# A change to a kernel

A Trainium2 kernel in raw Bass. Each change is traced through the code before it is run; then its result is given, and at the end why.

## The inputs

From the reference program:

~~~python
D_MODEL = 1024
BATCH = 1
SEQ = 256
DEPTH = 2
GRID_W = 64
CTX_LEN = 256
N_MOD = 6
NORM_EPS = 1e-6
NEG_INF = -1e30
ROPE_BASE = 10000.0
Q_BLOCK = 128
A_HEAD_DIM = 64
A_HEADS = D_MODEL // (2 * A_HEAD_DIM)
A_WIDTH = A_HEADS * A_HEAD_DIM
WIN_ROWS_MAX = 8
WIN_COLS = 16
B_WIDTH = D_MODEL // 2
B_CONV = 31
C_WIDTH = D_MODEL // 2
C_CONV = 3
D_QK_DIM = 64
D_V_DIM = 2 * D_QK_DIM
D_HEADS = D_MODEL // (4 * D_QK_DIM)
D_QK_COLS = D_HEADS * 2 * D_QK_DIM
D_WIDTH = D_HEADS * D_V_DIM
EVEN_IN = 3 * A_WIDTH + 2 * B_WIDTH
EVEN_OUT = A_WIDTH + B_WIDTH
ODD_IN = 3 * C_WIDTH + 2 * D_QK_COLS + D_WIDTH
ODD_OUT = C_WIDTH + D_WIDTH
N_GROUPS = 4
EXPERTS_PER_GROUP = 8
N_EXPERTS = N_GROUPS * EXPERTS_PER_GROUP
TOP_K = 2
D_EXPERT = D_MODEL // 4
N_EVEN = (DEPTH + 1) // 2
N_ODD = DEPTH // 2
kernel_name = "hybrid_natten_conformer_shortconv_diffattn_hmoe_dit"
_drawn_inputs = setup_inputs
def setup_inputs(seed: int = 0) -> dict:
    key = jax.random.key(seed)
    ks = iter(jax.random.split(key, 32))
    def nrm(shape, scale):
        return jax.random.normal(next(ks), shape, jnp.float32) * scale
    return {
        "x": nrm((BATCH, SEQ, D_MODEL), 1.0),
        "c": nrm((BATCH, D_MODEL), 1.0),
        "ctx": nrm((BATCH, CTX_LEN, D_MODEL), 1.0),
        "c_ctx": nrm((D_MODEL,), 1.0),
        "w_mod": nrm((DEPTH, D_MODEL, N_MOD * D_MODEL), D_MODEL ** -0.5),
        "b_mod": nrm((DEPTH, N_MOD * D_MODEL), 0.02),
        "norm_mix": 1.0 + nrm((DEPTH, D_MODEL), 0.05),
        "norm_ffn": 1.0 + nrm((DEPTH, D_MODEL), 0.05),
        "norm_final": 1.0 + nrm((D_MODEL,), 0.05),
        "even_w_in": nrm((N_EVEN, D_MODEL, EVEN_IN), D_MODEL ** -0.5),
        "even_w_out": nrm((N_EVEN, EVEN_OUT, D_MODEL), EVEN_OUT ** -0.5),
        "even_rpb": nrm((N_EVEN, A_HEADS, 2 * WIN_ROWS_MAX - 1, 2 * WIN_COLS - 1), 0.02),
        "even_dw": nrm((N_EVEN, B_CONV, B_WIDTH), B_CONV ** -0.5),
        "even_dw_b": nrm((N_EVEN, B_WIDTH), 0.01),
        "even_ln_g": 1.0 + nrm((N_EVEN, B_WIDTH), 0.05),
        "even_ln_b": nrm((N_EVEN, B_WIDTH), 0.01),
        "odd_w_in": nrm((N_ODD, D_MODEL, ODD_IN), D_MODEL ** -0.5),
        "odd_w_out": nrm((N_ODD, ODD_OUT, D_MODEL), ODD_OUT ** -0.5),
        "odd_conv": nrm((N_ODD, C_CONV, C_WIDTH), C_CONV ** -0.5),
        "odd_lambda": nrm((N_ODD, 4, D_QK_DIM), 0.1),
        "odd_subln": 1.0 + nrm((N_ODD, D_V_DIM), 0.05),
        "moe_wg": nrm((DEPTH, D_MODEL, N_GROUPS), D_MODEL ** -0.5),
        "moe_bg": nrm((DEPTH, N_GROUPS), 0.01),
        "moe_we": nrm((DEPTH, D_MODEL, N_EXPERTS), D_MODEL ** -0.5),
        "moe_be": nrm((DEPTH, N_EXPERTS), 0.01),
        "moe_w1": nrm((DEPTH, N_EXPERTS, D_MODEL, D_EXPERT), D_MODEL ** -0.5),
        "moe_w3": nrm((DEPTH, N_EXPERTS, D_MODEL, D_EXPERT), D_MODEL ** -0.5),
        "moe_w2": nrm((DEPTH, N_EXPERTS, D_EXPERT, D_MODEL), D_EXPERT ** -0.5),
    }
def setup_inputs(seed=0):
    import zlib
    import numpy as np
    out = dict(_drawn_inputs(seed))
    spreads = {}
    factors = {'even_rpb': 3.094, 'odd_subln': 2.754}
    for name, (base, spread) in spreads.items():
        noise = np.random.default_rng([zlib.crc32(name.encode()), seed]).standard_normal(out[name].shape)
        drawn = base * np.exp(spread * noise) if base else spread * noise
        out[name] = jnp.asarray(drawn.astype(out[name].dtype))
    for name, factor in factors.items():
        out[name] = (out[name] * factor).astype(out[name].dtype)
    return out
~~~

## The kernel

This version passes the check below. Parts that the changes do not touch are left out, as marked.

~~~python
from contextlib import ExitStack
import numpy as np
import concourse.bass as bass
from concourse import mybir
F32 = mybir.dt.float32
I32 = mybir.dt.int32
F16 = mybir.dt.float16
ALU = mybir.AluOpType
ACT = mybir.ActivationFunctionType
AX = mybir.AxisListType
P = 128
D = 1024
SEQ = 256
CTX = 256
TOK = SEQ + CTX
NCH = D // P
# ... lines 17 to 19 left out
NEG = -1e30
# ... lines 21 to 23 left out
PAD = TAPS // 2
D_HEADS = 4
LAM_INIT = 0.8 - 0.6 * float(np.exp(-0.3))
GROUPS = 4
PER_GROUP = 8
EXPERTS = GROUPS * PER_GROUP
BLK = 256
# ... lines 31 to 38 left out
C_ID, C_TRI, C_ONE, C_PLACE, C_IOTA, C_VAL, C_POW, C_OFF = 0, 128, 256, 384, 416, 480, 496, 528
# ... lines 40 to 42 left out
LATENT, CONTEXT = 0, 1
def constants():
# ... lines 45 to 65 left out
    axis, half, f = (i % 64) // 32, (i % 32) // 16, i % 16
# ... lines 67 to 69 left out
TILE_ORDER = {4: (1, 0, 3, 2), 2: (1, 0)}
# ... lines 71 to 81 left out
NORM_ORDER = [(1, 0, 3, 2), (3, 2, 1, 0), (1, 0, 3, 2), (1, 0), (1, 0)]
# ... lines 83 to 85 left out
def psum_plan():
    jobs, placed = [], {}
    def add(name, who, wide=1, bank=None):
        jobs.append((name, who, wide))
        placed[name] = bank
    def late(l):
        for (t, h), bank in LATE_BANKS.items():
            add(("late", l, t, h), "dve", bank=bank)
    def transposed(k, *tiles):
        for t in tiles:
            for a in (0, 1):
                add(("hT", k, t, a), "act" if a else "dve")
# ... lines 98 to 100 left out
    def by_rows(l, *tiles):
        for t in tiles:
            for a in (0, 1):
                add(("h2", l, t, a), "act")
    def norm_and_logits(l, early):
        k = 1 + 2 * l
        add(("out", l, 0, 0), "dve")
        transposed(k, 1)
        for t in early:
            add(("lgT", l, t), "act")
        add(("out", l, 0, 1), "dve")
        add(("lgT", l, 1), "act")
        for t in early + (1,):
            add(("lg", l, t), "dve")
        by_rows(l, *(early + (1,))[:1])
        transposed(k, 0)
        by_rows(l, *early[1:])
# ... lines 118 to 123 stand in the diff
        add(("col", 0, v), "dve")
        add(("u", 0, 1 - v), "act")
    add(("g", 0, 0), "act")
    add(("shift rows",), "dve")
    add(("g", 0, 1), "act")
    add(("shift",), "dve")
# ... lines 130 to 195 left out
        if n >= 1:
            add(("DO", n - 1), "dve")
        conv_halves(n)
    add(("DO", 2 * D_HEADS - 1), "dve")
# ... lines 200 to 206 stand in the diff
    late(1)
    plan, drained, last_of_bank, at = {}, {"act": 0, "dve": 0}, {}, 0
    for n, (name, who, wide) in enumerate(jobs):
        if placed[name] is None:
# ... lines 211 to 264 left out
def trunk(nc, A):
# ... lines 266 to 269 left out
    with ctx:
        def sb(name, shape, dt=F32):
            return ctx.enter_context(nc.sbuf_tensor(name, shape, dt))
        def sem(name):
            return ctx.enter_context(nc.semaphore(name))
        X = sb("X", [P, 4, D])
        ring = sb("ring", [P, RING, SLOT])
        RH = sb("RH", [P, 4096])
        RT = sb("RT", [P, 4096])
# ... lines 279 to 285 left out
        WR = sb("WR", [P, NCH, 64])
        piece = sb("piece", [P, BLK])
        RB = sb("RB", [P, GROUPS + EXPERTS])
        RM = sb("RM", [P, 2288])
# ... lines 290 to 292 left out
        cols = sb("cols", [P, 4, 2, 2, 4, 2])
# ... lines 294 to 299 left out
        ident = const[:, C_ID:C_ID + P]
        ones = const[:, C_ONE:C_ONE + P]
        iota = const[:, C_IOTA:C_IOTA + CAP]
        H = RH[:, :].rearrange("p (t d) -> p t d", t=4)
# ... lines 304 to 308 left out
        hT = RT[:, :].rearrange("p (c t) -> p c t", c=NCH)
# ... lines 310 to 312 left out
        PROBS = [PR[:, :, :], G[:, 0, :].rearrange("p (h k) -> p h k", h=2), G[:, 1, :].rearrange("p (h k) -> p h k", h=2)]
# ... lines 314 to 318 left out
        Y = RAB[:, 2048:4096].rearrange("p (c t) -> p c t", c=4)
        DP = RAB[:, 2048:4096].rearrange("p (n k) -> p n k", n=4)
        Z = RM[:, :].rearrange("p (c s t) -> p c s t", c=4, s=2)
# ... lines 322 to 327 left out
        BIAS = BIASF[:, 0:1536].rearrange("p (h j k) -> p h j k", h=4, j=6)
# ... lines 329 to 361 left out
        rstd = small[:, 40:60].rearrange("p (k t) -> p k t", k=5)
# ... lines 363 to 381 left out
        def temp(at, *shape):
            n = int(np.prod(shape))
            names = "abcd"[:len(shape)]
            return RM[:, at:at + n].rearrange(f"p ({' '.join(names)}) -> p {' '.join(names)}",
                                              **{k: v for k, v in zip(names, shape)})
        logits = temp(0, 4, GROUPS + EXPERTS)
# ... lines 388 to 390 left out
        best, best_keys = temp(208, 4, 8), temp(240, 4, 8)
        choices, ranked = temp(272, 2, 4, EXPERTS), temp(528, 2, 4, EXPERTS)
        gcand, ghot = temp(912, 4, GROUPS), temp(928, 4, GROUPS)
        rarg = temp(960, 5, 4)
        rexp = temp(980, 5, 4)
        gmax, least, gsum = [temp(1000 + 4 * i, 4) for i in range(3)]
        rank_of = temp(1020, 8)
        count = temp(1032, EXPERTS)
# ... lines 399 to 404 stand in the diff
        rows_of = PR[:, 1, 0:256].bitcast(F16).rearrange("p (n v e) -> p n v e", n=8, v=2)
        psum_full = sem("psum_full")
        mod_summed = sem("mod_summed")
        act_drained = sem("act_drained")
# ... lines 409 to 440 left out
        x_updated = sem("x_updated")
        h_stored = sem("h_stored")
# ... lines 443 to 465 left out
        y_scaled = sem("y_scaled")
        stored = sem("stored")
        lam_sums, lam_exp, lam_ready = sem("lam_sums"), sem("lam_exp"), sem("lam_ready")
        o_squared = sem("o_squared")
# ... lines 470 to 475 stand in the diff
        tiles_of = {0: 4, 1: 2}
        tokens = [P * tiles_of[l] for l in (0, 1)]
        hrow = [nc.dram_tensor(f"hrow{l}", [2 * tokens[l], 512], F32).ap() for l in (0, 1)]
        gate_row = {(l, v): nc.dram_tensor(f"gate_row{l}{v}", [2, D], F32).ap() for l in (0, 1) for v in (2, 5)}
# ... lines 480 to 482 left out
        xu_mix = [8, 8 + 8 + 4]
        xu_moe = [8 + 8, 8 + 8 + 4 + 4]
        def hT_drained(eng, k):
            last = NORM_ORDER[k][-1]
            drained(eng, "hT", k, last, 0)
            drained(eng, "hT", k, last, 1)
# ... lines 489 to 493 left out
        def full(eng, *name):
            eng.wait_ge(psum_full, plan[name]["full"])
            return bank_of(name)
        def drained(eng, *name):
            job = plan[name]
            eng.wait_ge(act_drained if job["who"] == "act" else dve_drained, job["drained"])
# ... lines 500 to 509 left out
        def load_result_gate(eng):
            for half in (0, 1):
                eng.dma_start(GY[CAP * half:CAP * (half + 1), :],
                              gate_row[1, 5][0:1, 512 * half:512 * (half + 1)].broadcast_to([CAP, 512])).then_inc(ld_gate[1, 5], 16)
        def load_gate(eng, l, v):
            streams = (LATENT, CONTEXT)[:2 - l]
            eng.wait_ge(gate_stored[l, v], 16 * len(streams))
            for s in streams:
                eng.dma_start(G[:, s, :], gate_row[l, v][s:s + 1, :].broadcast_to([P, D])).then_inc(ld_gate[l, v], 16)
        def bias_row(eng, v):
            bias = A["b_mod"][1].rearrange("(v j n) -> v j n", j=4, n=BLK)
            for s in (LATENT, CONTEXT):
                eng.dma_start(modrow[s:P:32, v, :], bias[v]).then_inc(ld_bias1[v], 16)
# ... lines 523 to 530 left out
        def position_bias(eng, h):
            rpb = A["even_rpb"]
            rows, cols = rpb.shape[2:]
            for half, row in ((0, 5), (1, 4)):
                src = bass.AP(rpb.tensor, (h * rows + row) * cols + WIN_COLS - GRID_W,
                              [[1, GRID_W], [cols, 6], [1, GRID_W]])
                eng.dma_start(BIAS[64 * half:64 * half + 64, h % 4, :, :], src).then_inc(
                    ld_bias[h % 4], 16)
        def router_weights(eng, l):
            for a in (0, 1):
                half = slice(512 * a, 512 * (a + 1))
# ... lines 542 to 551 left out
            def step(ins, wait=True):
                count[0] += 1
                ins.then_inc(semaphore, 1)
                if wait:
                    eng.wait_ge(semaphore, count[0])
# ... lines 557 to 560 left out
        def _(sp):
# ... lines 562 to 576 left out
            def columns(w, b, rows="features"):
                w = w[:, b * BLK:(b + 1) * BLK]
                def halves(slot):
# ... lines 580 to 766 left out
        def _(pe):
            order = iter(plan)
            used = [0]
            def open_bank(*name):
                assert next(order) == name, name
                for before in plan[name]["before"]:
                    drained(pe, *before)
                return bank_of(name)
            def close(mm):
                mm.then_inc(psum_full, 1)
# ... lines 777 to 779 left out
            def freed(mm):
                if free_due[0]:
                    mm.then_inc(ring_free, free_due[0])
                    free_due[0] = 0
# ... lines 784 to 799 left out
            def modulation_of_sums(v):
                bank = open_bank("mod", 1, v)
                pe.wait_ge(mod_summed, NCH * (SUMMED.index(v) + 1))
# ... lines 803 to 807 left out
            def warm(name, n):
                for before in plan[name]["before"]:
                    drained(pe, *before)
                for _ in range(n):
                    pe.matmul(bank_of(name)[:, BLK:2 * BLK].rearrange("p (r n) -> p r n", r=2), ident,
                              ident.unsqueeze(1).broadcast_to([P, 2, P]), start=True, stop=True)
            def columns_of(l, v):
                bank = open_bank("col", l, v)
                if v in (1, 4):
                    pe.wait_ge(row_scale, 2 * l + (1 if v == 1 else 2))
                else:
                    drained(pe, "mod", l, v)
                pick = ident.rearrange("p (j k) -> p j k", j=4)[:, :, 0:2]
                for hf in (0, 1):
                    mm = pe.matmul(bank[:, 8 * hf:8 * hf + 8].rearrange("p (j s) -> p j s", j=4),
# ... lines 823 to 831 stand in the diff
                        freed(mm)
                    close(mm)
            def by_feature(bank, w, ft, moving, modulated=None, stream=None):
                for c in range(NCH):
                    if stream is not None and c % 2 == 0:
                        drained(pe, "xT", stream, c // 2)
                    if modulated is not None:
                        pe.wait_ge(hT_latent, NCH * modulated + c + 1)
                        pe.wait_ge(hT_context, NCH * modulated + c + 1)
# ... lines 841 to 853 left out
            def feature_logits(l, t):
                k = 1 + 2 * l
                for a in (0, 1):
                    drained(pe, "hT", k, t, a)
                pe.wait_ge(ld_router[l], 16 * 6)
                bank = open_bank("lgT", l, t)
                for c in range(NCH):
                    p = 64 * (c % 2)
                    mm = pe.matmul(bank[p:p + 64, 0:P], WR[:, c, :], hT[:, c, P * t:P * (t + 1)],
                                   start=(c < 2), stop=(c >= NCH - 2))
                    freed(mm)
                close(mm)
            def token_logits(l, t):
                bank = open_bank("lg", l, t)
                drained(pe, "lgT", l, t)
                n = GROUPS + EXPERTS
# ... lines 870 to 877 stand in the diff
                        freed(mm)
                    close(mm)
            def out_of(bank, source, chunks, w, t, h):
                for b in (2 * h, 2 * h + 1):
                    for c in chunks:
                        mm = pe.matmul(bank[:, BLK * (b % 2):BLK * (b % 2 + 1)], source[:, c % 4, P * t:P * (t + 1)], w[b][:, c, :],
                                       start=(c == 0 and b % 2 == 0), stop=(c == NCH - 1), skip_group_check=True)
                        freed(mm)
                return mm
            def norm_and_logits(l, early, half):
                k = 1 + 2 * l
                half(0)
                transpose_tile(k, 1)
                for t in early:
                    feature_logits(l, t)
                half(1)
                feature_logits(l, 1)
                for t in early + (1,):
                    token_logits(l, t)
                tile_rows(l, (early + (1,))[0])
                transpose_tile(k, 0)
                for t in early[1:]:
                    tile_rows(l, t)
                if not early:
                    warm(("lgT", l, 0), 3)
                feature_logits(l, 0)
                token_logits(l, 0)
                for t in (1, 0) if early else (0,):
                    tile_rows(l, t)
# ... lines 907 to 921 left out
            def slot_rows(l, part):
# ... lines 923 to 937 left out
                for b in range(n_blocks):
                    pe.wait_ge(slot_hot, before + b + 2)
                    vs = slice(0, 2) if b else slice(1, 2)
# ... lines 941 to 943 left out
                        mm.then_inc(slot_used, 1)
                close(mm)
            def before_ranks(l, bank):
                drained(pe, *[n for n in list(plan)[:plan["rank", l]["n"]] if plan[n]["bank"] == bank][-1])
# ... lines 948 to 960 stand in the diff
                pe.wait_ge(first_ready, 1)
                for j in range(4):
                    mm = pe.transpose(ps[:, turned_bank, P * j:P * (j + 1)], first_rows[:, j:512:4], ident)
                mm.then_inc(xT_full, 1)
# ... lines 965 to 1063 left out
                def step(i, q, count):
                    T(*job_after(i, q, 1))
                    Hd(i, q - 1)
                    U(i, q)
                    if isinstance(i, int) and (i, q) == (LAST_GROUP, 1):
                        pe.wait_ge(late_ready, l + 1)
                    more(i, q, count, behind_down=True)
                    used(i, q - 1, (2,))
# ... lines 1072 to 1290 left out
            def mixed_half(t, h):
                bank = open_bank("out", 0, t, h)
                out_of(bank, aT, range(4), w, t, h)
                close(out_of(bank, Y, range(4, NCH), w, t, h))
                if t == 0:
                    free(2)
# ... lines 1297 to 1360 left out
            pe.wait_ge(x_updated, xu_moe[0] - 5)
# ... lines 1362 to 1398 left out
            for g in (0, 1):
                bank = open_bank("DT", g)
                for n in range(4):
                    pe.wait_ge(o_scaled, 4 * g + n + 1)
                    mm = pe.transpose(bank[:, P * n:P * (n + 1)], OD[:, 4 * g + n, :], ident)
                close(mm)
            drained(pe, "DT", 1)
            def mixed_half(t, h):
                open_bank("out", 1, t, h)
                close(out_of(banks[t, h], dT, range(4, NCH), w, t, h))
                if t == 0:
# ... lines 1410 to 1417 stand in the diff
            slot_rows(1, 0)
            first_turned(1)
            slot_rows(1, 1)
            experts(1)
        @block.scalar
        def _(act):
# ... lines 1424 to 1429 left out
            def drain(out, bank, func=ACT.Copy, **kw):
                act.activation(out, bank, func, **kw).then_inc(act_drained, 1)
# ... lines 1432 to 1438 left out
            def first_norm_tile(t):
                act.wait_ge(ld_x if t < 2 else ld_ctx, 16)
                step(act.activation(H[:, t, :], X[:, t, :], ACT.Square, accum_out=sumsq[:, 0, t:t + 1]))
                act.activation(root[:, 0, t:t + 1], sumsq[:, 0, t:t + 1], ACT.Sqrt,
                               scale=1.0 / D, bias=eps).then_inc(norm_root, 1)
            def squares_of(l, t, h, after=False):
                T, part = tiles_of[l], sumsq_parts[:, l, t, :]
                k = 2 + 2 * l if after else 1 + 2 * l
                place = NORM_ORDER[k].index(t)
                act.wait_ge(x_updated, (xu_moe if after else xu_mix)[l] - 2 * T + 2 * place + h + 1)
                half = slice(512 * h, 512 * (h + 1))
                junk = back[t][:, D * h:D * h + 512] if after and t != 2 else H[:, t, half]
                step(act.activation(junk, X[:, t, half], ACT.Square, accum_out=part[:, h:h + 1]))
                if h == 0:
                    step(act.activation(part[:, 2:3], part[:, 0:1], ACT.Identity, scale=1.0 / D, bias=eps))
                else:
                    act.activation(root[:, k, t:t + 1], part[:, 1:2], ACT.Sqrt,
                                   scale=1.0 / D, bias=part[:, 2:3]).then_inc(norm_root, 1)
            def combine_pair(l, first):
                units = [(t, h) for t in TILE_ORDER[tiles_of[l]][first:first + 2] for h in (0, 1)]
                if first:
                    for t, h in units:
                        y = back[t][:, D * h:D * h + 512]
                        act.wait_ge(y_back[t][h], 16)
                        act.activation(y, y, ACT.Identity, scale=topw[:, t, 0:1]).then_inc(y_scaled, 1)
                for t, h in units:
                    squares_of(l, t, h, after=True)
            def stream_T(s):
                for i in (1, 3):
                    bank = full(act, "xT", s, i)
                    for r in (0, 1):
                        ins = act.activation(hT[:, 2 * i + r, SEQ * s:SEQ * (s + 1)], bank[:, SEQ * r:SEQ * (r + 1)], ACT.Identity,
                                             scale=cols[:, 2, 1, r, i, s:s + 1], bias=cols[:, 2, 0, r, i, s:s + 1])
                    ins.then_inc(act_drained, 1)
            def rows_reversed(x):
                return x.rearrange("p (r t) -> p r t", t=GRID_W)[:, :, ::-1]
            def transposed(k):
                for t in NORM_ORDER[k]:
                    bank = full(act, "hT", k, t, 1)
                    drain(hT[:, 4:8, P * t:P * (t + 1)], bank.rearrange("p (j t) -> p j t", j=4))
            def modulated(l, t):
                k, s = 1 + 2 * l, t // 2
                bank = full(act, "hT", k, t, 1)
                drained(act, "col", l, 3)
                drained(act, "col", l, 4)
                for j in range(4):
                    c = 4 + j
# ... lines 1486 to 1491 stand in the diff
            def tile_rows(l, t):
                for a in (0, 1):
                    drain(H[:, t, 512 * a:512 * (a + 1)], full(act, "h2", l, t, a))
                drained(act, "h2", l, t, 1)
                act.dma_start(hrow[l][2 * P * t:2 * P * (t + 1), :].rearrange("(p r) d -> p (r d)", r=2),
                              H[:, t, :]).then_inc(h_stored, 16)
            def norm_and_logits(l, early):
                squares_of(l, 0, 0)
                modulated(l, 1)
                for t in early + (1,):
                    feature_logits(l, t)
                squares_of(l, 0, 1)
                tile_rows(l, (early + (1,))[0])
                modulated(l, 0)
                for t in early[1:]:
                    tile_rows(l, t)
                feature_logits(l, 0)
                for t in (1, 0) if early else (0,):
                    tile_rows(l, t)
            def router_exps(l):
                act.wait_ge(router_max, l + 1)
                act.activation(rexp[:, :, :], rarg[:, :, :], ACT.Exp).then_inc(router_exp, 1)
# ... lines 1514 to 1596 left out
            for c in range(NCH):
                act.activation(hT[:, c, SEQ:TOK], hT[:, c, SEQ:TOK], ACT.Identity,
                               scale=cols[:, 0, 1, c % 2, c // 2, CONTEXT:CONTEXT + 1]).then_inc(hT_context, 1)
# ... lines 1600 to 1606 left out
            for c in range(NCH):
                if c == NCH - 1:
                    full(act, "u", 0, 1)
                act.activation(hT[:, c, SEQ:TOK], hT[:, c, SEQ:TOK], ACT.Identity,
                               bias=cols[:, 0, 0, c % 2, c // 2, CONTEXT:CONTEXT + 1]).then_inc(hT_context, 1)
            act.wait_ge(z_clear, 1)
            drained(act, "shift")
            for f in (0, 1):
                bank = full(act, "u", 0, f)
                for s in (LATENT, CONTEXT):
                    ins = act.activation(Z[:, f, s, PAD:PAD + SEQ], bank[:, SEQ * s:SEQ * (s + 1)], ACT.Identity,
                                         bias=first_shift[:, 2 * f + s:2 * f + s + 1])
                ins.then_inc(act_drained, 1)
            def exps(n):
# ... lines 1621 to 1623 left out
                for hh in (0, 1):
                    ins = act.activation(PROBS[n % 3][:, hh, keys], bank[:, hh, keys], ACT.Exp, bias=nmax[:, 2 * n + hh:2 * n + hh + 1],
# ... lines 1626 to 1681 left out
            drain(SD, full(act, "var"), ACT.Sqrt, scale=1.0 / 512, bias=eps)
            for ct in range(4):
                act.wait_ge(ln_scaled, ct + 1)
                act.activation(Y[:, ct, :], Y[:, ct, :], ACT.Silu, scale=chan[:, ct, 32:33],
                               bias=chan[:, ct, 33:34]).then_inc(b_ready, 1)
# ... lines 1687 to 1706 left out
            def diff_exps(n):
                act.wait_ge(max_ready, UNITS + n + 1)
                for m in (0, 1):
                    drain(DP[:, 2 * (n % 2) + m, :], ps[:, plan["DS", n, m]["bank"], :], ACT.Exp,
                          bias=nmax[:, 2 * n + m:2 * n + m + 1], accum_out=sums[:, 2 * (n % 4) + m:2 * (n % 4) + m + 1])
            def conv_halves(n):
                for what, b, ft in CONV_WITH[n]:
                    if what == "cc":
                        drain(CC[:, 2 * b + ft, :], full(act, what, b, ft)[:, 0:SEQ])
            for b in (0, 1):
                for f in (0, 1):
                    drain(DQ[:, 2 * b + f, :], full(act, "dq", b, f)[:, 0:SEQ], scale=64 ** -0.5)
            stream_T(CONTEXT)
            for b in (0, 1):
                for f in (0, 1):
                    drain(DK[:, 2 * b + f, :], full(act, "dk", b, f))
            for b in (0, 1):
                for f in (0, 1):
                    bank = full(act, "dv", b, f)
                    drain(V[:, 2 * f:2 * f + 2, BLK * b:BLK * (b + 1)], bank.rearrange("p (t n) -> p t n", t=2))
# ... lines 1727 to 1729 left out
            for n in range(2 * D_HEADS):
# ... lines 1731 to 1733 left out
                drain(DPT[n % 2], bank.rearrange("p (c t) -> p c t", c=2))
# ... lines 1735 to 1742 left out
            table(ACT.Sqrt)
            act.wait_ge(o_squared, 2 * D_HEADS)
            act.activation(droot, dss, ACT.Sqrt, scale=1.0 / P, bias=eps).then_inc(o_root, 1)
            for g in (0, 1):
# ... lines 1747 to 1753 stand in the diff
            combine_pair(1, 0)
            for i, t in enumerate(TILE_ORDER[2]):
                for h in (0, 1):
                    half = slice(512 * h, 512 * (h + 1))
                    act.wait_ge(final_ready, 2 * i + h + 1)
                    act.dma_start(A["out"][0, P * t:P * (t + 1), half], H[:, t, half]).then_inc(stored, 16)
        @block.vector
        def _(dve):
            step = chained(dve, dve_step)
            def done(ins):
                ins.then_inc(dve_drained, 1)
# ... lines 1765 to 1780 left out
            def summed(v):
                first, sums_of = at["mod1", v], row_sums[v]
                count = NCH * SUMMED.index(v)
                for c in range(NCH):
# ... lines 1785 to 1788 left out
                    if c == 0:
                        ins = dve.tensor_scalar(sums_of, w, weight_of_row, None, ALU.mult)
                    else:
                        dve.wait_ge(mod_summed, count + c)
                        ins = dve.scalar_tensor_tensor(out=sums_of, in0=w, scalar=weight_of_row, in1=sums_of,
                                                       op0=ALU.mult, op1=ALU.add)
                    ins.then_inc(mod_summed, 1)
            def normed_tile(k, t):
                dve.wait_ge(norm_root, h_before[k] + NORM_ORDER[k].index(t) + 1)
                step(dve.reciprocal(rstd[:, k, t:t + 1], root[:, k, t:t + 1]))
                dve.tensor_scalar(H[:, t, :], X[:, t, :], rstd[:, k, t:t + 1], None, ALU.mult).then_inc(x_normed, 1)
            def final_tile(t):
                dve.wait_ge(norm_root, h_before[4] + NORM_ORDER[4].index(t) + 1)
                step(dve.reciprocal(rstd[:, 4, t:t + 1], root[:, 4, t:t + 1]))
                dve.wait_ge(ld_final, 16)
                for h in (0, 1):
                    half = slice(512 * h, 512 * (h + 1))
                    dve.scalar_tensor_tensor(out=H[:, t, half], in0=X[:, t, half], scalar=rstd[:, 4, t:t + 1], in1=GF[:, half],
                                             op0=ALU.mult, op1=ALU.mult).then_inc(final_ready, 1)
            def transposed(k):
                for t in NORM_ORDER[k]:
                    bank = full(dve, "hT", k, t, 0)
                    done(dve.tensor_copy(hT[:, 0:4, P * t:P * (t + 1)], bank.rearrange("p (j t) -> p j t", j=4)))
            def modulated(l, t):
                k, s = 1 + 2 * l, t // 2
                bank = full(dve, "hT", k, t, 0)
                drained(dve, "col", l, 3)
                drained(dve, "col", l, 4)
                for c in range(4):
                    ins = dve.tensor_scalar(hT[:, c, P * t:P * (t + 1)], bank[:, P * c:P * (c + 1)],
                                            cols[:, k, 1, c % 2, c // 2, s:s + 1], cols[:, k, 0, c % 2, c // 2, s:s + 1],
                                            ALU.mult, ALU.add)
                done(ins)
            def gated_half(l, t, h):
                i = 2 * NORM_ORDER[1 + 2 * l].index(t) + h
                before = xu_mix[l] - 2 * tiles_of[l]
                bank = full(dve, "out", l, t, h)
                gate_loaded(dve, l, 2)
                if i >= 2:
                    dve.wait_ge(x_updated, before + i - 1)
                half = slice(512 * h, 512 * (h + 1))
                done(dve.tensor_tensor(PR[:, i % 2, :], bank, G[:, t // 2, half], ALU.mult))
                drained(dve, "out", l, t, h)
                dve.tensor_tensor(X[:, t, half], X[:, t, half], PR[:, i % 2, :], ALU.add).then_inc(x_updated, 1)
            def biased_logits(l, t):
                bank = full(dve, "lg", l, t)
                dve.wait_ge(ld_router[l], 16 * 6)
                done(dve.tensor_tensor(logits[:, t, :], bank[:, 0:GROUPS + EXPERTS], RB[:, :], ALU.add))
            def norm_and_logits(l, early):
                gated_half(l, 0, 0)
                modulated(l, 1)
                gated_half(l, 0, 1)
                for t in early + (1,):
                    biased_logits(l, t)
                normed_tile(1 + 2 * l, 0)
                rest = slice(1, tiles_of[l])
                if l == 1:
                    step(dve.memset(rarg[:, :, :], 0.0))
                group_choice(l, rest)
# ... lines 1848 to 1853 stand in the diff
                g, gc, gh = logits[:, ts, 0:GROUPS], gcand[:, ts, :], ghot[:, ts, :]
                of_group = [P, n, GROUPS]
                step(dve.tensor_reduce(gmax[:, ts], g, AX.X, ALU.max))
                step(dve.tensor_tensor(rarg[:, ts, :], g, gmax[:, ts].unsqueeze(2).broadcast_to(of_group), ALU.subtract))
                step(dve.scalar_tensor_tensor(out=gc, in0=rarg[:, ts, :], scalar=0.0,
                                              in1=const[:, C_FALL:C_FALL + GROUPS].unsqueeze(1).broadcast_to(of_group),
# ... lines 1860 to 1866 left out
            def group_choice_of(l, t):
                drained(dve, "lg", l, t)
                g = logits[:, t, 0:GROUPS]
                step(dve.tensor_reduce(gmax[:, t:t + 1], g, AX.X, ALU.max))
                step(dve.scalar_tensor_tensor(out=gcand[:, t, :], in0=g, scalar=gmax[:, t:t + 1], in1=const[:, C_FALL:C_FALL + GROUPS],
                                              op0=ALU.is_ge, op1=ALU.mult))
                step(dve.tensor_reduce(least[:, t:t + 1], gcand[:, t, :], AX.X, ALU.max))
                step(dve.tensor_scalar(ghot[:, t, :], gcand[:, t, :], least[:, t:t + 1], NEG, ALU.not_equal, ALU.mult))
                step(dve.tensor_tensor(masked[:, t, :].rearrange("p (g e) -> p g e", g=GROUPS),
                                       ghot[:, t, :].unsqueeze(2).broadcast_to([P, GROUPS, PER_GROUP]),
                                       logits[:, t, GROUPS:].rearrange("p (g e) -> p g e", g=GROUPS), ALU.add))
                step(dve.tensor_scalar(rarg[:, t, :], g, gmax[:, t:t + 1], None, ALU.subtract), wait=False)
            def two_choices(ts):
# ... lines 1880 to 1901 left out
                                              in1=const[:, C_PLACE:C_PLACE + EXPERTS], op0=ALU.is_ge, op1=ALU.mult))
                step(dve.scalar_tensor_tensor(out=cand[:, t, :], in0=masked[:, t, :], scalar=best[:, t, 0:1],
                                              in1=in_two[:, t, :], op0=ALU.is_ge, op1=ALU.add))
                step(dve.max(best_keys[:, t, :], cand[:, t, :]))
                step(dve.tensor_tensor(choices[:, :, t, :], cand[:, t, :].unsqueeze(1).broadcast_to([P, 2, EXPERTS]),
# ... lines 1907 to 1914 stand in the diff
                for k in (0, 1):
                    step(dve.tensor_tensor(rows_of[:, k * T:(k + 1) * T, :, :],
                                           choices[:, k, 0:T, :].unsqueeze(2).broadcast_to([P, T, 2, EXPERTS]),
                                           const[:, C_VAL + 8 * k:C_VAL + 8 * k + 2 * T].rearrange("p (t v) -> p t v", v=2)
                                           .unsqueeze(3).broadcast_to([P, T, 2, EXPERTS]), ALU.mult), wait=False)
                bank = full(dve, "rank", l)
# ... lines 1921 to 1926 left out
                step(dve.tensor_tensor(ranked[:, :, 0:T, :], choices[:, :, 0:T, :],
                                       bank[:, 0:EXPERTS * T].rearrange("p (t e) -> p t e", t=T).unsqueeze(1)
                                       .broadcast_to([P, 2, T, EXPERTS]), ALU.mult), wait=False)
# ... lines 1930 to 1952 left out
                drained(dve, "rank", l)
# ... lines 1954 to 1974 left out
                step(dve.tensor_tensor(late_by_choice[:, 0, :, :, :], of_late, topw[:, 0:2, :].rearrange("p t k -> p k t")
                                       .unsqueeze(3).broadcast_to(of_token), ALU.mult), wait=False)
# ... lines 1977 to 1981 left out
            def experts(l):
# ... lines 1983 to 2012 left out
                def late_slots():
                    dve.wait_ge(routed, l + 1)
                    for t in (0, 1):
# ... lines 2016 to 2019 left out
                        ins = dve.tensor_scalar(first_weight[:, t, :], ident, topw[:, t, 0:1], None, ALU.mult)
# ... lines 2021 to 2175 left out
            for ct in range(4):
                ins = dve.scalar_tensor_tensor(out=Y[:, ct, :], in0=bank, scalar=-1.0 / 512, in1=Y[:, ct, :],
# ... lines 2178 to 2301 left out
            diff_output(2 * D_HEADS - 1)
            dve.wait_ge(o_root, 1)
            step(dve.reciprocal(drstd, droot))
            for n in range(2 * D_HEADS):
                dve.tensor_scalar(OD[:, n, :], OD[:, n, :], drstd[:, n:n + 1], None, ALU.mult).then_inc(o_scaled, 1)
# ... lines 2307 to 2313 stand in the diff
            for t in (1, 0):
                final_tile(t)
        @block.gpsimd
        def _(pool):
            step = chained(pool, pool_step)
            step(pool.memset(WR[:, :, :], 0.0), wait=False)
            step(pool.memset(modrow[:, :, :], 0.0), wait=False)
            pool.memset(grow[:, :, :], 0.0).then_inc(zeroed, 1)
            pool.memset(RM[:, :], 0.0).then_inc(z_clear, 1)
            def mask(h):
                pool.wait_ge(ld_bias[h % 4], 32 * (h // 4 + 1))
                for half in (0, 1):
# ... lines 2326 to 2329 left out
                    ins = pool.affine_select(out=hi, in_=hi, compare_op=ALU.is_ge, fill=NEG, base=54,
# ... lines 2331 to 2333 left out
                    else:
                        ins.then_inc(bias_ready, 1)
# ... lines 2336 to 2338 left out
            def experts(l):
                n0 = EXPERTS * l
                pool.wait_ge(h_stored, 16 * (4 if l == 0 else 6))
# ... lines 2342 to 2346 left out
                def gather(i, q):
# ... lines 2348 to 2350 left out
                    col = idx[:, 0, 0, e:e + 1] if isinstance(e, int) else idx[:, 0, 0, bass.ds(e, 1)]
                    pool.tensor_copy(GIDX[q % 4], col).then_inc(gidx_ready, 1)
# ... lines 2353 to 2357 left out
                def scatter(i, q):
# ... lines 2359 to 2361 left out
                    col = idx[:, 0, 1, e:e + 1] if isinstance(e, int) else idx[:, 0, 1, bass.ds(e, 1)]
                    pool.tensor_copy(SIDX[b], col).then_inc(sidx_ready, 1)
# ... lines 2364 to 2492 left out
~~~

## The check

Each version is built for the chip and then run in the instruction-level simulator with its race detector on. The run must end, and the outputs must be finite and agree with the reference within bounds. A version can fail by a data race, a semaphore race, a deadlock, NaN or inf, wrong values, a read of memory that it has not written, or a refusal by the build. The simulator fills memory that was never written with NaN and refuses most reads of bytes that still belong to an earlier tile.

## Change 1, to the kernel above

~~~diff
--- before.py
+++ after.py
@@ -118,6 +118,23 @@
         add(("lgT", l, 0), "act")
         add(("lg", l, 0), "dve")
         by_rows(l, *((1, 0) if early else (0,)))
+    def raw_logits_first(l):
+        k = 1 + 2 * l
+        add(("out", l, 0, 0), "dve")
+        transposed(k, 1)
+        add(("out", l, 0, 1), "dve")
+        add(("shift logits", l), "dve")
+        add(("rT", l, 0), "act")
+        add(("lgT", l, 1), "act")
+        add(("rT", l, 1), "dve")
+        add(("lg", l, 1), "dve")
+        add(("lgT", l, 0), "act")
+        add(("h2", l, 1, 0), "dve")
+        add(("lg", l, 0), "dve")
+        add(("hT", k, 0, 0), "act")
+        add(("h2", l, 1, 1), "act")
+        add(("hT", k, 0, 1), "act")
+        by_rows(l, 0)
     transposed(0, *NORM_ORDER[0])
     for v in (1, 0):
         add(("mod", 0, v), "dve")
@@ -200,7 +217,7 @@
     for g in (0, 1):
         add(("DT", g), "act")
     mixed(1, 1)
-    norm_and_logits(1, ())
+    raw_logits_first(1)
     add(("rank", 1), "dve")
     add(("slots", 1, 0), "dve")
     add(("slots", 1, 1), "dve")
@@ -399,6 +416,9 @@
         words = temp(1128, EXPERTS // PER_LOOP)
         at_slot = RM[:, 1136:1648].bitcast(F16).rearrange("p (b n s) -> p b n s", b=2, n=8)
         LT = RM[:, 1648:2160].rearrange("p (t n) -> p t n", t=4)
+        scaled_router = temp(1136, NCH, 64)
+        shifted_router = temp(528, NCH, GROUPS + EXPERTS)
+        shift_sums, shift_of_logits = RM[:, 2160:2196], RM[:, 2196:2232]
         first_key = RM[:, 1064:1066]
         first_hot = RM[:, 1648:1776].rearrange("p (t s) -> p t s", t=2)
         first_rows = RT[:, 3456:3968]
@@ -470,6 +490,7 @@
         o_root = sem("o_root")
         o_scaled = sem("o_scaled")
         final_ready = sem("final_ready")
+        router_scaled, router_shifted = sem("router_scaled"), sem("router_shifted")
         ld_router = [sem(f"ld_router{l}") for l in (0, 1)]
         shift_copied = sem("shift_copied")
         rot_ready = sem("rot_ready")
@@ -823,9 +844,9 @@
                                    modrow[:, v, P * hf:P * (hf + 1)], pick, start=True, stop=True)
                     freed(mm)
                 close(mm)
-            def transpose_tile(k, t):
+            def transpose_tile(k, t, halves=(0, 1)):
                 pe.wait_ge(x_normed, h_before[k] + NORM_ORDER[k].index(t) + 1)
-                for a in (0, 1):
+                for a in halves:
                     bank = open_bank("hT", k, t, a)
                     for j in range(4):
                         mm = pe.transpose(bank[:, P * j:P * (j + 1)], H[:, t, 512 * a + P * j:512 * a + P * (j + 1)], ident)
@@ -870,8 +891,50 @@
                 for p in (0, 64):
                     mm = pe.matmul(bank[:, 0:n], LT[:, t, :], ident[:, p:p + n], start=(p == 0), stop=(p == 64))
                 close(mm)
-            def tile_rows(l, t):
+            def shift_logits(l):
+                bank = open_bank("shift logits", l)
+                pe.wait_ge(router_shifted, 1)
+                close(pe.matmul(bank[:, 0:GROUPS + EXPERTS], ones, shift_sums, start=True, stop=True))
+            def raw_turned(l, a):
+                k = 1 + 2 * l
+                pe.wait_ge(x_updated, xu_mix[l] - 2 * tiles_of[l] + 2 * NORM_ORDER[k].index(0) + a + 1)
+                bank = open_bank("rT", l, a)
+                for j in range(4):
+                    mm = pe.transpose(bank[:, P * j:P * (j + 1)], X[:, 0, 512 * a + P * j:512 * a + P * (j + 1)], ident)
+                    freed(mm)
+                close(mm)
+            def raw_logits(l):
                 for a in (0, 1):
+                    drained(pe, "rT", l, a)
+                pe.wait_ge(router_scaled, 1)
+                bank = open_bank("lgT", l, 0)
+                for c in range(NCH):
+                    p = 64 * (c % 2)
+                    mm = pe.matmul(bank[p:p + 64, 0:P], scaled_router[:, c, :], hT[:, c, 0:P],
+                                   start=(c < 2), stop=(c >= NCH - 2))
+                    freed(mm)
+                close(mm)
+            def raw_logits_first(l, half):
+                k = 1 + 2 * l
+                half(0)
+                transpose_tile(k, 1)
+                half(1)
+                shift_logits(l)
+                raw_turned(l, 0)
+                feature_logits(l, 1)
+                raw_turned(l, 1)
+                token_logits(l, 1)
+                raw_logits(l)
+                tile_rows(l, 1, (0,))
+                token_logits(l, 0)
+                transpose_tile(k, 0, (0,))
+                tile_rows(l, 1, (1,))
+                transpose_tile(k, 0, (1,))
+                for a in (0, 1):
+                    drained(pe, "hT", k, 0, a)
+                    tile_rows(l, 0, (a,))
+            def tile_rows(l, t, halves=(0, 1)):
+                for a in halves:
                     bank = open_bank("h2", l, t, a)
                     for j in range(4):
                         mm = pe.transpose(bank[:, P * j:P * (j + 1)], hT[:, 4 * a + j, P * t:P * (t + 1)], ident)
@@ -948,13 +1011,13 @@
             def first_products(l):
                 bank = ps[:, first_bank, :]
                 before_ranks(l, first_bank)
-                drained(pe, "h2", l, 0, 1)
                 pe.wait_ge(first_hot_ready, 1)
-                T = tiles_of[l]
-                for t in range(T):
+                for t in TILE_ORDER[tiles_of[l]]:
+                    for a in (0, 1):
+                        drained(pe, "h2", l, t, a)
                     for a in (0, 1):
                         mm = pe.matmul(bank[CAP * a:CAP * (a + 1), :], first_hot[:, t, :], H[:, t, 512 * a:512 * (a + 1)],
-                                       start=(t == 0), stop=(t == T - 1))
+                                       start=(t == 1), stop=(t == 0))
                 mm.then_inc(first_full, 1)
             def first_turned(l):
                 before_ranks(l, turned_bank)
@@ -1410,8 +1473,8 @@
                     free(2)
             for h in (0, 1):
                 mixed_half(1, h)
-            norm_and_logits(1, (), lambda h: mixed_half(0, h))
-            warm(("rank", 1), 4)
+            raw_logits_first(1, lambda h: mixed_half(0, h))
+            warm(("rank", 1), 2)
             ranks(1)
             warm(("slots", 1, 0), 1)
             first_products(1)
@@ -1486,6 +1549,37 @@
                     ins = act.activation(hT[:, c, P * t:P * (t + 1)], bank[:, P * j:P * (j + 1)], ACT.Identity,
                                          scale=cols[:, k, 1, c % 2, c // 2, s:s + 1], bias=cols[:, k, 0, c % 2, c // 2, s:s + 1])
                 ins.then_inc(act_drained, 1)
+            def modulated_half(l, t, a):
+                k, s = 1 + 2 * l, t // 2
+                bank = full(act, "hT", k, t, a)
+                drained(act, "col", l, 3)
+                drained(act, "col", l, 4)
+                for j in range(4):
+                    c = 4 * a + j
+                    ins = act.activation(hT[:, c, P * t:P * (t + 1)], bank[:, P * j:P * (j + 1)], ACT.Identity,
+                                         scale=cols[:, k, 1, c % 2, c // 2, s:s + 1], bias=cols[:, k, 0, c % 2, c // 2, s:s + 1])
+                ins.then_inc(act_drained, 1)
+            def rows_copied(l, t, a):
+                drain(H[:, t, 512 * a:512 * (a + 1)], full(act, "h2", l, t, a))
+            def rows_stored(l, t):
+                for a in (0, 1):
+                    drained(act, "h2", l, t, a)
+                act.dma_start(hrow[l][2 * P * t:2 * P * (t + 1), :].rearrange("(p r) d -> p (r d)", r=2),
+                              H[:, t, :]).then_inc(h_stored, 16)
+            def raw_logits_first(l):
+                squares_of(l, 0, 0)
+                modulated(l, 1)
+                drain(hT[:, 0:4, 0:P], full(act, "rT", l, 0).rearrange("p (j t) -> p j t", j=4))
+                feature_logits(l, 1)
+                squares_of(l, 0, 1)
+                feature_logits(l, 0)
+                modulated_half(l, 0, 0)
+                rows_copied(l, 1, 1)
+                rows_stored(l, 1)
+                modulated_half(l, 0, 1)
+                for a in (0, 1):
+                    rows_copied(l, 0, a)
+                rows_stored(l, 0)
             def feature_logits(l, t):
                 bank = full(act, "lgT", l, t)
                 drain(LT[:, t, :], bank[:, 0:P])
@@ -1747,7 +1841,7 @@
                 drain(dT[:, 2 * g:2 * g + 2, :], full(act, "DT", g).rearrange("p (h q) -> p h q", h=2), ACT.Identity, scale=sublns)
             for h in (0, 1):
                 squares_of(1, 1, h)
-            norm_and_logits(1, ())
+            raw_logits_first(1)
             router_exps(1)
             table(ACT.Silu)
             experts(1)
@@ -1848,6 +1942,36 @@
                 modulated(l, 0)
                 two_choices(rest)
                 biased_logits(l, 0)
+            def scaled_router_of(l):
+                k, n = 1 + 2 * l, GROUPS + EXPERTS
+                dve.wait_ge(ld_router[l], 16 * 6)
+                drained(dve, "col", l, 3)
+                drained(dve, "col", l, 4)
+                by_chunk = [cols[:, k, v, :, :, LATENT].rearrange("p h j -> p j h").unsqueeze(3) for v in (0, 1)]
+                dve.tensor_tensor(scaled_router.rearrange("p (j h) n -> p j h n", h=2), WR[:, :, :].rearrange("p (j h) n -> p j h n", h=2),
+                                  by_chunk[1].broadcast_to([P, NCH // 2, 2, 64]), ALU.mult).then_inc(router_scaled, 1)
+                step(dve.tensor_tensor(shifted_router.rearrange("p (j h) n -> p j h n", h=2),
+                                       WR[:, :, 0:n].rearrange("p (j h) n -> p j h n", h=2),
+                                       by_chunk[0].broadcast_to([P, NCH // 2, 2, n]), ALU.mult))
+                dve.tensor_reduce(shift_sums, shifted_router.rearrange("p c n -> p n c"), AX.X, ALU.add).then_inc(router_shifted, 1)
+            def raw_logits_first(l):
+                k, n = 1 + 2 * l, GROUPS + EXPERTS
+                gated_half(l, 0, 0)
+                modulated(l, 1)
+                scaled_router_of(l)
+                gated_half(l, 0, 1)
+                done(dve.tensor_tensor(shift_of_logits, full(dve, "shift logits", l)[:, 0:n], RB[:, :], ALU.add))
+                done(dve.tensor_copy(hT[:, 4:8, 0:P], full(dve, "rT", l, 1).rearrange("p (j t) -> p j t", j=4)))
+                biased_logits(l, 1)
+                normed_tile(k, 0)
+                step(dve.memset(rarg[:, :, :], 0.0))
+                done(dve.tensor_copy(H[:, 1, 0:512], full(dve, "h2", l, 1, 0)))
+                drained(dve, "shift logits", l)
+                done(dve.scalar_tensor_tensor(out=logits[:, 0, :], in0=full(dve, "lg", l, 0)[:, 0:n], scalar=rstd[:, k, 0:1],
+                                              in1=shift_of_logits, op0=ALU.mult, op1=ALU.add))
+                both = slice(0, 2)
+                group_choice(l, both)
+                two_choices(both)
             def group_choice(l, ts):
                 n = ts.stop - ts.start
                 drained(dve, "lg", l, ts.start)
@@ -1907,8 +2031,9 @@
                                        best_keys[:, t, 0:2].unsqueeze(2).broadcast_to([P, 2, EXPERTS]), ALU.is_equal))
             def route(l):
                 T = tiles_of[l]
-                group_choice_of(l, 0)
-                two_choices(slice(0, 1))
+                if l == 0:
+                    group_choice_of(l, 0)
+                    two_choices(slice(0, 1))
                 dve.tensor_tensor(chosen[:, 0:T, :], first_choice[:, 0:T, :], second_choice[:, 0:T, :],
                                   ALU.add).then_inc(one_hot, 1)
                 dve.tensor_tensor(rarg[:, 4, 0:T], best[:, 0:T, 1], best[:, 0:T, 0], ALU.subtract).then_inc(router_max, 1)
@@ -2307,7 +2432,7 @@
             for h in (0, 1):
                 gated_half(1, 1, h)
             normed_tile(3, 1)
-            norm_and_logits(1, ())
+            raw_logits_first(1)
             route(1)
             experts(1)
             late_pair(1)
~~~

### Trace

1. Hunks, in order.
 - The plan gains `raw_logits_first`: 17 jobs against 14, with new jobs "shift logits" and two "rT".
 - Layer 1 uses it in the plan.
 - RM gains `scaled_router` (1136:1648), `shifted_router` (528:816), `shift_sums` (2160:2196) and `shift_of_logits` (2196:2232).
 - Two semaphores, `router_scaled` and `router_shifted`, are added.
 - PE: `transpose_tile` and `tile_rows` take halves; `shift_logits`, `raw_turned`, `raw_logits` and the new driver appear.
 - `first_products` runs tiles (1, 0) and waits for each "h2".
 - The call site changes and the rank warm-up falls from 4 to 2.
 - ACT gains half drains, row copies and stores, and its call changes.
 - DVE gains `scaled_router_of` and its driver; `route` skips tile 0's choice for layer 1; its call changes.

2. Does PE open banks in plan order, as `assert next(order) == name` demands? Plan: out00, hT1a0, hT1a1, out01, shift, rT0, lgT1, rT1, lg1, lgT0, h2(1,0), lg0, hT(0,0), h2(1,1), hT(0,1), h2(0,0), h2(0,1). PE: `half(0)`, `transpose_tile(k, 1)`, `half(1)`, `shift_logits`, `raw_turned(l, 0)`, `feature_logits(l, 1)`, `raw_turned(l, 1)`, `token_logits(l, 1)`, `raw_logits`, `tile_rows(l, 1, (0,))`, `token_logits(l, 0)`, then the halves. All 17 agree. The first four jobs equal the old four, so the banks holding the earlier partial sums of out00 and out01 see an unchanged prefix.

3. Drain counts run per engine in plan order, so each engine must drain in that order.
 - ACT plan: hT1a1, rT0, lgT1, lgT0, hT(0,0), h2(1,1), hT(0,1), h2(0,0), h2(0,1). ACT code: `modulated`, the rT0 drain, `feature_logits(l, 1)`, `feature_logits(l, 0)`, `modulated_half(l, 0, 0)`, `rows_copied(l, 1, 1)`, `modulated_half(l, 0, 1)`, two copies. Equal.
 - DVE plan: out00, hT1a0, out01, shift, rT1, lg1, h2(1,0), lg0. The code has the same eight `done` calls in that order, two inside `gated_half` and one inside `modulated`.

4. Is there a waiting cycle?
 - `shift_logits` waits for `router_shifted`, which DVE raises after hT1a0 is full and before it needs out01.
 - `raw_turned(1, a)` waits for x_updated 20-4+2+a+1 = 19, then 20. `gated_half(1, 0, h)` follows tile 1's two updates (17, 18) and gives exactly 19 and 20.
 - DVE's rT1 copy follows the second.
 - `normed_tile(3, 0)` needs ACT's `squares_of(l, 0, 1)`, which follows lgT1; PE issues that without needing tile 0's norm.
 - ACT's lgT0 needs `raw_logits`, which needs rT0, rT1 and `router_scaled`, all raised earlier.
 - DVE's h2(1,0) copy precedes its lg0 drain, and PE issues h2(1,0) first. hT(0,0) needs x_normed, already raised by then.
 No cycle appears among the printed waits.

5. Can tile 0's columns of hT be overwritten too soon? Raw data goes to `hT[:, 0:4, 0:P]` by ACT and `hT[:, 4:8, 0:P]` by DVE. Both start after a full rT, behind `half(1)` on PE; the Trainium skill's tensor engine page says matmuls complete in program order, so earlier PE readers are done. `raw_logits` waits for both drains. `modulated_half` then overwrites each half after a full hT(0,a), which PE closes after `raw_logits`. The h2 transposes wait for `drained(pe, "hT", k, 0, a)`. Closed both ways.

6. H has mixed writers. DVE writes `H[:, 1, 0:512]` once h2(1,0) is full, after PE transposed H tile 1. ACT's store waits in `rows_stored` for both h2 halves, including the DVE counter. `H[:, 0, 0:512]` is rewritten after h2(0,0) is full, when both tile 0 transposes have finished. h_stored still grows by two stores, so pool's 16 * 6 is met. `first_products` waits for each half of the tile before reading it. Its order (1, 0) matches `start=(t == 1)` and `stop=(t == 0)`, so accumulation opens and closes rightly.

7. Who writes the RM temporaries, and who else uses them? `shifted_router` is written with a waiting `step`, then reduced; the reduce raises `router_shifted`. 528:816 overlaps `ranked` and 32 columns past it. DVE later waits for full "shift logits", which PE closes only after `router_shifted`, so the reduce is finished before those bytes are reused by DVE. `scaled_router` covers `at_slot` exactly. PE's last read precedes lgT0, and DVE passes lg0 before routing. `shift_sums` begins where LT ends (2160), and 2232 is below 2288. Who held these bytes earlier in layer 1 is partly in omitted alias lines; no printed layer 1 user conflicts.

8. Is the arithmetic equal? `modulated` computes x·rstd·cols[k,1] + cols[k,0] with chunk c at [c%2, c//2]. `by_chunk` rearranges (h, j) to (j, h), so c = 2j+h matches WR. The raw product is scaled by `rstd[:, k, 0:1]`. The shift is summed over chunks by the reduce and over partitions by `ones`, with RB added once. The scale of `ones` is in omitted code, but `scalar=-1.0 / 512` after a channel sum fits a value of 1. WR columns 36:64 were zeroed by DVE, so their scaled copies are zero.

9. Are the operands legal? The products have shape [P, 4, 2, 64] or [P, 4, 2, 36]: three free dimensions, the same rank as the printed `rows_of` operands. `shift_of_logits` takes one PSUM input and one SBUF input, as does the final `scalar_tensor_tensor`; the PSUM page allows one PSUM tensor input to VectorE. `shift_sums` is a 36-column moving operand. GpSimd touches no PSUM here.

10. Is the new scalar chain safe on DVE? rstd is produced by a waiting `step`. `shift_of_logits` is guarded by `drained(dve, "shift logits", l)`. `group_choice(l, both)` waits for lg at `ts.start` = 0; lg0 is the later DVE drain, so lg1 is covered. The rarg memset is a waiting step. `route` then skips only what `group_choice(l, both)` and `two_choices(both)` have done.

11. What of later banks? Three more jobs may shift the bank of "rank". `before_ranks` searches the plan for the last job in a bank, so its wait follows the change. How `first_bank` and `turned_bank` are chosen is left out, so a conflict there cannot be shown or excluded. `free(2)` after `half(1)` is paid by the next `freed`, in `raw_turned`, which is later than the reads it reports.

12. Forecast: no printed line yields a fault. The riskiest new access is `scaled_router` and the raw hT columns sharing bytes with other data. The raw columns close by `drained(pe, "rT", l, a)` and the full hT waits, and `scaled_router` by lg0. What remains is the unseen bank choice and older RM or hT aliases, where a race would be the likeliest failure. A pass is expected.

Verdict before the run: it passes the check (chance of passing: 77 in 100).

### Result

The version passed the check. It also gave the right result on a Trainium2 chip.

## Why change 1 passed

A near version deadlocked:

~~~text
DeadlockException: Deadlock detected!
simulate(): machine quiescent with 20 timeline(s) still parked — deadlock:
  Core 0: ACT waits for an instruction of its own.
  The program has branches, so an instruction said to be still to come may never run.
  Core 0: ACT is stuck at I-8678 (DMACopy, kernel.py:1566): act_drained (Sem102) is 133 and must be >= 134. ACT I-8685 (Activation, kernel.py:1558) would add 1
~~~

From that version to this one:

~~~diff
--- before.py
+++ after.py
@@ -132,7 +132,7 @@
         add(("h2", l, 1, 0), "dve")
         add(("lg", l, 0), "dve")
-        for a in (0, 1):
-            add(("hT", k, 0, a), "act")
+        add(("hT", k, 0, 0), "act")
         add(("h2", l, 1, 1), "act")
+        add(("hT", k, 0, 1), "act")
         by_rows(l, 0)
     transposed(0, *NORM_ORDER[0])
@@ -845,7 +845,7 @@
                     freed(mm)
                 close(mm)
-            def transpose_tile(k, t):
+            def transpose_tile(k, t, halves=(0, 1)):
                 pe.wait_ge(x_normed, h_before[k] + NORM_ORDER[k].index(t) + 1)
-                for a in (0, 1):
+                for a in halves:
                     bank = open_bank("hT", k, t, a)
                     for j in range(4):
@@ -928,6 +928,7 @@
                 tile_rows(l, 1, (0,))
                 token_logits(l, 0)
-                transpose_tile(k, 0)
+                transpose_tile(k, 0, (0,))
                 tile_rows(l, 1, (1,))
+                transpose_tile(k, 0, (1,))
                 for a in (0, 1):
                     drained(pe, "hT", k, 0, a)
~~~

A drain wait is a count, so ACT must drain in the plan's order. In `raw_logits_first` it runs `modulated_half(l, 0, 0)`, `rows_copied(l, 1, 1)`, `rows_stored(l, 1)`, `modulated_half(l, 0, 1)`. The plan now lists hT(0,0), h2(1,1), hT(0,1), so the count stored for h2(1,1) is met before the store.

The near version listed both hT halves before h2(1,1). That makes the count for h2(1,1) include hT(0,1). Its message fits: the DMACopy I-8678 needs act_drained >= 134 but finds 133, and the missing increment is Activation I-8685, later on the same engine. That is the `hrow` store in `rows_stored`, held by `drained(act, "h2", l, t, a)`, with I-8685 in `modulated_half(l, 0, 1)`. The message names neither, but its lines do: counted from the hunk header `+1549`, less the one line that the repair adds above, 1566 is the `act.dma_start` of `rows_stored` and 1558 the `act.activation` of `modulated_half`. ACT stands in front of its own increment.

Splitting `transpose_tile` into `(0,)` and `(1,)` around `tile_rows(l, 1, (1,))` keeps PE on the reordered plan, as `assert next(order) == name` requires. The deciding rule is that a job's `drained` value is its place among its engine's drains. The lines that fill that value are left out, but the printed `drained, last_of_bank, at = {}, {"act": 0, "dve": 0}, {}, 0` part of the plan's set-up and the message's 133 against 134 fit it. The message confirms the stuck wait.

The trace in hindsight. The forecast was right. Step 3 decided it: its nine ACT drains and eight DVE drains, recounted, match the plan. Steps 1, 4 and 7 recount too: 17 against 14 jobs, waits 19 and 20, 528:816 passing `ranked` by 32. Step 4's x_normed "already raised by then" is unsupported: no printed line orders it, but `transpose_tile` waits for it itself. Step 8 guessed that `ones` holds 1, and step 11 left `first_bank` and `turned_bank` open. Step 7 left earlier RM aliases open. The simulator pass settles these doubts for the check, and the correct chip run supports the values.

To carry over. When jobs are reordered in a plan that turns order into semaphore counts, compare the plan's order per draining engine with that engine's code, especially where the engine waits for its own drain before a store.
